# A change to a kernel

A Trainium2 kernel in raw Bass. Each change is traced through the code before it is run; then its result is given, and at the end why.

## The inputs

From the reference program:

~~~python
D_MODEL = 2048
BATCH = 1
SEQ = 256
DEPTH = 1
D_MIX = D_MODEL
NSA_HEADS = 8
NSA_KV_HEADS = 2
NSA_GROUP = NSA_HEADS // NSA_KV_HEADS
NSA_HEAD_DIM = 128
NSA_WIDTH = NSA_HEADS * NSA_HEAD_DIM
NSA_KV_WIDTH = NSA_KV_HEADS * NSA_HEAD_DIM
CMP_BLOCK = 32
CMP_STRIDE = 16
SLC_BLOCK = 64
SLC_TOP_N = 16
WINDOW = 512
SLC_QBLK = 64
WIN_QBLK = 128
RWKV_WIDTH = D_MIX - NSA_WIDTH
RWKV_HEAD_DIM = 64
RWKV_HEADS = RWKV_WIDTH // RWKV_HEAD_DIM
DECAY_LORA = 64
AAA_LORA = 64
SHIFT_COLS = 3 * RWKV_WIDTH + DECAY_LORA + AAA_LORA
NUM_BUCKETS = 32
MAX_DISTANCE = 1024
NORM_EPS = 1e-6
RWKV_GN_EPS = 64e-5
COL_Q = NSA_WIDTH
COL_KV = 6 * NSA_KV_WIDTH
COL_GATE = 3 * NSA_HEADS
COL_ZA = NSA_WIDTH
COL_ZB = RWKV_WIDTH
IN_COLS = COL_Q + COL_KV + COL_GATE + COL_ZA + SHIFT_COLS + COL_ZB
DEPTH_2 = 2
CHUNK = 64
Q_BLOCK = 128
N_MIXERS = 4
EPS = 1e-6
NEG_INF = -1e30
A_WIDTH = D_MODEL
A_HEADS = 16
A_HEAD_DIM = A_WIDTH // (2 * A_HEADS)
T5_BUCKETS = 32
T5_MAX_DIST = 128
B_HEADS = 4
def setup_inputs(seed=0):
    out = dict(first_inputs(seed))
    for name, value in second_inputs(seed + 1).items():
        if name != "x":
            out[name + "_2"] = value
    return out
def setup_inputs(seed=0):
    import zlib
    import numpy as np
    out = dict(_drawn_inputs(seed))
    spreads = {}
    factors = {'cmp_pos_k': 8.0,
     'rwkv_ln_b': 2.71,
     'a_qk_g_2': 5.78,
     'a_lambda_2': 5.82,
     'a_subln_g_2': 7.053,
     'b_gate_bias_2': 3.388,
     'b_out_g_2': 7.303}
    for name, (base, spread) in spreads.items():
        noise = np.random.default_rng([zlib.crc32(name.encode()), seed]).standard_normal(out[name].shape)
        drawn = base * np.exp(spread * noise) if base else spread * noise
        out[name] = __import__('jax').numpy.asarray(drawn.astype(out[name].dtype))
    for name, factor in factors.items():
        out[name] = (out[name] * factor).astype(out[name].dtype)
    return out
~~~

## The kernel

This version passes the check below. Parts that the changes do not touch are left out, as marked.

~~~python
import math
from contextlib import ExitStack
import numpy as np
import concourse.bass as bass
from concourse import mybir
F32 = mybir.dt.float32
F32R = mybir.dt.float32r
ACT = mybir.ActivationFunctionType
ALU = mybir.AluOpType
AX = mybir.AxisListType.X
P = 128
S = 256
NT = S // P
D = 2048
KT = D // P
PIECES = 4
HEAD, LATE = 4, 10
KP = KT // PIECES
NEG = -1e30
# ... lines 20 to 24 left out
T2_Q, T2_K, T2_G, T2_V = 0, 16, 32, 48
T3_Q, T3_K, T3_LR, T3_G, T3_V = 0, 8, 16, 32, 48
NCMP, OWN = 15, 7
CMP_BLOCK, CMP_STRIDE = 32, 16
NSA_H, DIFF_H = 8, 16
# ... lines 30 to 32 left out
K_ID, K_ONE, K_BLK, K_LOW, K_UP, K_UPI, K_LV1T, K_LV = 0, 128, 256, 384, 512, 640, 768, 896
# ... lines 34 to 50 left out
    for lv in range(5):
        b, j = 2 << lv, np.arange(LQ_W[lv])[None, :]
        col = j if lv < ODD else j // b * 2 * b + b + j % b
# ... lines 54 to 57 left out
    for tt in range(NT):
        end = np.arange(NCMP) * CMP_STRIDE + CMP_BLOCK - 1
# ... lines 60 to 62 left out
    return np.concatenate([np.asarray(c, np.float32) for c in cols], axis=1)
# ... lines 64 to 67 left out
    return np.concatenate([halves, whole], axis=1).astype(np.float32)
def half_sums(k, pe, n, rows, out, sq, first, last):
    at = K_WIN2 + 62 - 2 * n
# ... lines 71 to 85 left out
def view(ap, dims):
    return bass.AP(ap.tensor, ap.offset, [list(ap.ap[0])] + [list(d) for d in dims])
# ... lines 88 to 93 left out
def semaphores(nc, ctx, prefix, names):
    sems = [ctx.enter_context(nc.semaphore(f"{prefix}_{n}")) for n in names.split()]
    def clear():
        nums = sorted(s.num for s in sems)
        while nums:
            n = 1
            while n < len(nums) and nums[n] == nums[0] + n:
                n += 1
            nc.gpsimd.sem_clear(range(nums[0], nums[0] + n))
            nums = nums[n:]
    ctx.callback(clear)
    return sems
def sbuf(nc, ctx, name, shape, dt=F32):
    return ctx.enter_context(nc.sbuf_tensor(name, shape, dt))
RAW, RING, LEAD = 6, 4, 3
ODD = 2
CW = 256
# ... lines 111 to 128 left out
        kind, at, width = plan[c]
        k0, nk, c0, n = part(kind, width, q)
# ... lines 131 to 134 left out
def tiles(kind, col, n):
    return [(kind if WIDE else "T", (col + CW * j,), CW) for j in range(n)]
def one_tile(kind, col):
    return [(kind if WIDE else "T", (col,), P)]
def toks(col, n):
    if LONG:
        return [("V", (col + 2 * CW * j,), 2 * CW) for j in range(n // 2)]
    return [("tok", (col + CW * j,), CW) for j in range(n)]
class Gemm:
    def __init__(self, k, weights, plan, places, final, head=0):
        self.k, self.weights, self.following, self.head = k, weights, None, head
        self.chunks = [dict(kind=kind, width=width, dst=dst, after=after)
                       for (kind, _, width), (dst, after) in zip(plan, places, strict=True)]
        self.p0, self.c0 = k.pieces, k.chunks
# ... lines 149 to 155 left out
        self.starts, at = [], 0
        for c, _ in self.order:
# ... lines 158 to 160 left out
        self.units, self.sums, self.firsts, self.out = [], [], [], []
# ... lines 162 to 178 left out
    def end(self, c):
        return self.starts[self.last[c] + 1] if self.last[c] + 1 < self.n else self.slots
# ... lines 181 to 184 left out
        _, nk, _, n = part(self.chunks[c]["kind"], self.chunks[c]["width"], q)
        return nk * n
    def bank(self, c, u=0):
        return self.k.ps[:, c if 2 <= c < self.head else G_BANK + (self.units[c] + u) % 2, :]
    def free(self, pe, c, u=0):
        n = self.units[c] + u - 2
        if n >= 0 and not 2 <= c < self.head:
            pe.wait_ge(*self.k.released[n])
    def load(self, e, upto):
        k = self.k
        while self.loaded < min(upto, self.n):
            i = self.loaded
            p, m = self.p0 + i, self.elements(i)
            if p >= RAW:
                e.wait_ge(k.lo_made, p - RAW + 1)
            e.dma_start(k.raw[:, p % RAW, 0:m], self.weights[i, :, 0:m]).then_inc(k.raw_in[p % RAW], 16)
            self.loaded += 1
# ... lines 202 to 212 left out
    def piece(self, pe, i):
        k, p, (c, q) = self.k, self.p0 + i, self.order[i]
        spec = self.chunks[c]
        kind, w = spec["kind"], spec["width"]
        k0, nk, _, n = part(kind, w, q)
# ... lines 218 to 224 left out
        if kind == "V":
            for tt in range(NT):
                if q == 0 and tt:
                    self.free(pe, c, tt)
                ts, os = slice(tt * P, tt * P + P), self.bank(c, tt)
# ... lines 230 to 241 left out
        for kk in range(nk if kind != "V" else 0):
# ... lines 243 to 262 left out
            else:
                o = self.bank(c)
                for tt in range(NT):
# ... lines 266 to 268 left out
                    ts = slice(tt * P, tt * P + P)
# ... lines 270 to 274 left out
    def done(self, e, c, u=None):
        k, spec = self.k, self.chunks[c]
        if u == 0 and spec["kind"] == "V":
            e.wait_ge(k.tok_half, self.firsts[c] + 1)
        elif u is not None and spec["kind"] == "W":
            e.wait_ge(k.piece_used, self.p0 + self.first[c] + 2 * u + 2)
        else:
            e.wait_ge(k.piece_used, self.p0 + self.last[c] + 1)
    def pe(self, pe, first=0, upto=None):
        for i in range(first, self.n if upto is None else upto):
            yield from self.piece(pe, i)
    def act(self, act, evac, made=0, first=0, upto=None):
        return self.side(lambda g, i: g.hi(act, i), evac, made, first, upto)
    def dve(self, dve, evac, made=0, first=0, upto=None):
# ... lines 289 to 293 left out
        kind = self.chunks[c]["kind"]
# ... lines 295 to 297 left out
        elif i in self.last:
            evac(c, int(kind == "V"))
    def side(self, split, evac, made, first, upto):
        for i in range(first, self.n if upto is None else upto):
# ... lines 302 to 311 left out
            end = self.starts[i + 1] if i + 1 < self.n else self.slots
# ... lines 313 to 319 left out
def merged(slots, stages, at, s0=0):
    n = 0
    for s, _ in enumerate(slots, s0):
# ... lines 323 to 326 left out
def advance(steps, n):
    for _ in range(n):
        next(steps)
def drained(steps):
    for _ in steps:
        pass
def scaled_evac(k, g, dve, c, u):
    spec = g.chunks[c]
# ... lines 335 to 339 left out
    if spec["kind"] == "W":
        dst = spec["dst"][:, u, :]
# ... lines 342 to 349 left out
    k.nc.vector.tensor_tensor(spec["dst"], g.bank(c)[:, 0:nt * S].rearrange("p (j t) -> p j t", j=nt),
                              view(k.rsb[:, 0:1], [[0, nt], [1, S]]), ALU.mult).then_inc(k.evac_d, 1)
def token_evac(k, g, act, c, u):
    spec = g.chunks[c]
# ... lines 354 to 364 left out
def woven(slots, stages, at, s0=0):
    n = 0
    for s, _ in enumerate(slots, s0):
# ... lines 368 to 372 left out
NSA_A, NSA_WAIT = 5, 60
def nsa_slots(at):
    now = at[FINISHED] + NSA_WAIT
# ... lines 376 to 379 left out
    for _ in range(NSA_H):
# ... lines 381 to 383 left out
class SparseMixer:
# ... lines 385 to 394 left out
        self.sc = ar[:, 0:2304].rearrange("p (b r n) -> p b r n", b=3, r=2)
# ... lines 396 to 398 left out
        self.bias_a = ar[:, 8192:8192 + NSA_A * 3 * P].rearrange("p (h n) -> p h n", h=NSA_A)
        self.bias_b = room[:, 2304:2304 + (NSA_H - NSA_A) * 3 * P].rearrange("p (h n) -> p h n", h=NSA_H - NSA_A)
# ... lines 401 to 413 left out
    def table(self, h):
        return self.bias_a[:, h, :] if h < NSA_A else self.bias_b[:, h - NSA_A, :]
    def loads(self, sp, g, done):
# ... lines 417 to 425 left out
        parts_a = toeplitz_parts(k, sp, self.bias_a, 0, NSA_A, self.bi)
        parts_b = toeplitz_parts(k, sp, self.bias_b, NSA_A, NSA_H - NSA_A, self.bi)
# ... lines 428 to 432 left out
    def pe_stages(self, pe):
        k = self.k
        ident = k.con[:, K_ID:K_ID + P]
# ... lines 436 to 442 left out
        def turned(n):
            pe.wait_ge(self.hr, 2)
            pe.transpose(k.ps[:, 4 + n, 256:256 + 2 * NCMP], self.hidt[self.own[n], :],
                         ident[self.own[n], self.own[n]]).then_inc(self.hd, 1)
# ... lines 447 to 462 left out
        def turn(h):
            pe.wait_ge(self.nrm, 4 * h + 4)
            if h:
                pe.wait_ge(self.pte, h)
            for br in range(2):
                for b in range(3):
                    mm = pe.transpose(k.ps[:, 2 + br, b * P:(b + 1) * P],
                                      self.sc[:, h % 3, br, b * P:(b + 1) * P], ident)
            mm.then_inc(self.tpd, 1)
# ... lines 472 to 487 left out
        for tt in range(NT):
# ... lines 489 to 515 left out
        for tt in range(NT):
# ... lines 517 to 547 left out
    def act_stages(self, act):
        k, nc = self.k, self.k.nc
        def exps(h):
            act.wait_ge(self.nm2, 2 * h + 2)
            for br in range(2):
                for tt in range(NT):
                    rows = slice(P, 3 * P) if tt else slice(0, P)
# ... lines 555 to 567 left out
        for tt in range(NT):
# ... lines 569 to 624 left out
    def dve_stages(self, dve):
# ... lines 626 to 628 left out
        def before(h):
# ... lines 630 to 636 left out
            for tt in range(NT):
                rows = slice(P, 3 * P) if tt else slice(0, P)
                nc.vector.tensor_reduce(st[:, h, 0, :, tt], self.sc[:, h % 3, :, rows], AX, ALU.max,
                                        negate=True).then_inc(self.nm2, 1)
        def after(h):
# ... lines 642 to 647 left out
            for br in range(2):
                for tt in range(NT):
                    rows = slice(P, 3 * P) if tt else slice(0, P)
# ... lines 651 to 659 left out
        for n, (t, row) in enumerate(((T_KC, B_POSK), (T_VC, B_POSV))):
# ... lines 661 to 671 left out
        for tt, n in enumerate((OWN, NCMP)):
# ... lines 673 to 698 left out
        for tt in range(NT):
# ... lines 700 to 746 left out
def first_plan():
    def rows(base, hh):
        return tiles("W", C_ZA + (8 + base + 4 * hh) * P, 2)
    out = one_tile("T", C_ZA + 32 * P)
# ... lines 751 to 765 left out
def stage_slots(g):
    end = g.end
    at = [end(0) + 14, end(0) + 17, end(0) + 22]
    for hh in range(2):
        c = R_RVK + 6 * hh
        now = max(at[-1] + 2, end(c) + 2)
        at.append(now)
        waits = (end(c + 1), 0, 0, 0, end(c + 2), end(c + 3), 0, 0, 0, end(c + 4), 0, 0, 0, end(c + 5), 0, 0, 0)
        for after, gap in zip(waits, PREPARE_GAPS[hh]):
# ... lines 775 to 780 left out
        for _ in range(4):
# ... lines 782 to 786 left out
def first_layer(k, a, g, xt, following):
    nc = k.nc
    con = k.con
    ident, one, blk = (con[:, c:c + P] for c in (K_ID, K_ONE, K_BLK))
# ... lines 791 to 795 left out
    pre, va, vb = ar[0:16, 6936:7064], ar[0:81, 7064:7192], ar[0:B_END, 7192:7320]
# ... lines 797 to 802 left out
    rows = k.proj[:, 62:64, :].rearrange("p j t -> p (j t)")
# ... lines 804 to 828 left out
    def tok(t, ch, u, par):
        at = ch * 512 + u * P + 64 * par
# ... lines 831 to 865 left out
    def bank(par, y):
        return k.ps[:, 2 * par + y, :]
    def side_bank(par):
        return k.ps[:, 4 + par, :]
    at = stage_slots(g)
    late = nsa_slots(at)
    with ExitStack() as ctx:
# ... lines 873 to 880 left out
        tr, gd, tp, hi, lo, sq, ms, rt, rs, dg, bc, tr2, vec, rb, rbc = semaphores(
# ... lines 882 to 899 left out
        def spread_out(pe, done):
            for u in range(4):
                rows = slice(32 * u, 32 * u + 32)
# ... lines 903 to 1468 left out
        with nc.Block(no_gpsimd_drain=True) as block:
# ... lines 1470 to 1491 left out
            def _(pool):
                nc.gpsimd.memset(tn[32:33, :], NEG).then_inc(neg, 1)
                def load(dst, src, sem, n):
                    pool.dma_start(dst, src).then_inc(sem, 16)
                    n[0] += 16
                row = 0
                for nm, n in VA_ROWS[1:]:
                    src = a[nm][0]
                    src = src.rearrange("h d -> (h d)") if nm == "rwkv_r_k" else src
# ... lines 1501 to 1543 left out
            def _(pe):
# ... lines 1545 to 1555 left out
                pe.transpose(k.ps[:, 5, 0:16], pre, ident[0:16, 0:16]).then_inc(tr, 1)
                steps = chained(g.pe(pe), following.pe(pe, 0, PIECES))
                for kt in range(KT):
# ... lines 1559 to 1568 left out
                    mm.then_inc(tp, 1)
                merged(woven(steps, pe_stages(pe), at, 2 * KP), sparse.pe_stages(pe), late, 2 * KP)
            @block.scalar
            def _(act):
                act.wait_ge(gd, 1)
                nc.scalar.activation(warm, k.va[:, 0:1], ACT.Copy)
                for kt in range(KT):
                    act.wait_ge(tp, kt + 1)
# ... lines 1577 to 1588 left out
                steps = chained(g.act(act, lambda c, u: token_evac(k, g, act, c, u), RAW),
# ... lines 1590 to 1592 left out
            def _(dve):
# ... lines 1594 to 1606 left out
                nc.vector.tensor_scalar(st[:, 1, :], st[:, 0, :], 1.0 / D, EPS, ALU.mult, ALU.add).then_inc(ms, 1)
# ... lines 1608 to 1613 left out
                def evac(c, u):
                    if c == 0:
                        dve.wait_ge(bc, 1)
                        nc.vector.tensor_copy(k.rsb[:], k.ps[:, 0, 0:S]).then_inc(rs, 1)
                        dve.wait_ge(rs, 2)
                    scaled_evac(k, g, dve, c, u)
                steps = chained(g.dve(dve, evac, RAW), following.dve(dve, None, LEAD, 0, PIECES))
                merged(woven(steps, dve_stages(dve), at), sparse.dve_stages(dve), late)
def split_high(k, act, tiles, source, done):
    n = tiles.stop - tiles.start
    k.nc.scalar.activation(k.rounded[:, tiles, :], k.proj[:, source:source + n, :], ACT.Copy).then_inc(done, 1)
def split_low(k, dve, tiles, source, made, count, done):
    n = tiles.stop - tiles.start
    dve.wait_ge(made, count)
    k.nc.vector.tensor_tensor(k.rounded[:, source:source + n, :], k.proj[:, source:source + n, :],
                              k.rounded[:, tiles, :].bitcast(F32), ALU.subtract).then_inc(done, 1)
# ... lines 1630 to 1636 stand in the diff
    return (tiles("T", 0, HEAD) + tiles("W", HEAD * CW, 16 - HEAD) + toks(2 * D, 8) + tiles("W", 3 * D, 8))
def second_places(tile_rooms, tok_rooms):
    return tile_rooms(T2_Q, 16) + tok_rooms(T2_V, 16, 8) + tile_rooms(T2_G, 8)
QUADS = 4
def second_slots(g):
    end = g.end
    at = [g.starts[LATE] + 12]
    for m in range(QUADS):
        first = max(at[-1], end(2 * m + 1) + 2)
        at += [first, first + 7]
    at.append(end(7) + 16)
# ... lines 1648 to 1650 left out
    now = end(15) + 15
# ... lines 1652 to 1654 left out
    for _ in range(QUADS):
# ... lines 1656 to 1658 left out
    for _ in range(DIFF_H + 1):
# ... lines 1660 to 1662 left out
        now = max(now, end(D_G + n) + 2)
        at.append(now)
    return at + [now + 6]
def second_layer(k, a, g1, g2, g3, yg, xtok):
    nc = k.nc
    ident = k.con[:, K_ID:K_ID + P]
    one = k.con[:, K_ONE:K_ONE + P]
    xt = k.xt
    last = len(g1.chunks) - 1
    with ExitStack() as ctx:
        ar = k.arena
        sq = ar[:, 4096:5120].rearrange("p (n t) -> p n t", n=2)
        acc = ar[:, 5120:6144].rearrange("p (n t) -> p n t", n=2)
        rsy, ms = ar[:, 9984:10240], sbuf(nc, ctx, "t1_ms", [P, S])
        mst = sbuf(nc, ctx, "t1_mst", [P, NT])
        xin, sqd, acd, ssd, msd, rtd, rsd, tm, tp, xd, hd, ld, s2, a2, b2, m2, q2, r2 = semaphores(
# ... lines 1679 to 1686 stand in the diff
        eps = sbuf(nc, ctx, "df_eps", [P, 1])
        sc = ar[:, 8448:9984].rearrange("p (a b n) -> p a b n", a=2, b=2)
        st = sbuf(nc, ctx, "df_st", [P, 2, 3, 2, NT])
# ... lines 1690 to 1697 left out
        (bi, bm, li, ch, sp2, rcd, l1, l2, l3, l4, sqd2, ssd2, rnd, rsd2, xn, sco, pre, nm2, exd, rc2, at1, att, tpd, pte, pvd, sqo, sso,
         epd, rto, od, sg, oo) = semaphores(
            nc, ctx, "df",
            "bi bm li ch sp2 rcd l1 l2 l3 l4 sqd ssd rnd rsd xn sco pre nm2 exd rc2 at1 att tpd pte pvd sqo sso epd rto od sg oo")
        rows = (slice(0, P), slice(P, 3 * P))
        at = second_slots(g2)
# ... lines 1704 to 1711 stand in the diff
            for u in range(4):
                mm = half_sums(k, pe, i, 32, k.ps[32 * u:32 * u + 32, f, 0:S], dsq4[:, u * S:(u + 1) * S],
                               i == 0, i == QUADS - 1)
            mm.then_inc(ssd2, 1)
        def spread(pe, m):
# ... lines 1717 to 1721 left out
            for u in range(4):
                rows = slice(32 * u, 32 * u + 32)
                mm = pe.matmul(k.ps[:, 2 + u, 0:S], chosen[rows, i * P:i * P + P], rnq[rows, :], start=True, stop=True)
            mm.then_inc(sp2, 1)
        def pe_stages(pe):
# ... lines 1727 to 1741 left out
                yield
            for i in range(DIFF_H + 1):
                h = i - 1
# ... lines 1745 to 1751 stand in the diff
                        o = k.ps[:, t, :]
                        pe.matmul(o[:, 0:P], q[:, 0:P], key[:, 0:P], start=True, stop=True)
                        mm = pe.matmul(o[:, P:3 * P], q[:, P:S], key, start=True, stop=True)
                    mm.then_inc(sco, 1)
                yield
                if i:
                    pe.wait_ge(att, 2 * h + 2)
                    for b in range(3):
                        mm = pe.transpose(k.ps[:, 2, b * P:(b + 1) * P], sc[:, h % 2, 0, b * P:(b + 1) * P], ident)
# ... lines 1761 to 1763 left out
                if i:
                    pe.wait_ge(pte, h + 1)
                    pe.wait_ge(k.evac_a, k.evacs[g2.c0 + D_V + h // V_HEADS + 1][0])
# ... lines 1767 to 1783 left out
        def act_stages(act):
# ... lines 1785 to 1787 left out
            for m in range(2 * QUADS):
                act.wait_ge(k.evac_d, k.evacs[g2.c0 + 2 * m + 2][1])
# ... lines 1790 to 1805 left out
            for i in range(DIFF_H + 1):
                h = i - 1
                yield
                if i:
                    act.wait_ge(tpd, h + 1)
                    nc.scalar.activation(pt, k.ps[:, 2, 0:3 * P], ACT.Copy).then_inc(pte, 1)
# ... lines 1812 to 1833 left out
            for n in range(8):
                act.wait_ge(k.evac_d, k.evacs[g2.c0 + D_G + n + 1][1])
# ... lines 1836 to 1844 left out
        def dve_stages(dve):
# ... lines 1846 to 1849 left out
            dve.wait_ge(li, 16)
            nc.vector.tensor_tensor(lp, lv4[:, 0:4:2, :], lv4[:, 1:4:2, :], ALU.mult).then_inc(l1, 1)
            dve.wait_ge(l1, 4)
            nc.vector.tensor_reduce(ls[:, 0:2], lp, AX, ALU.add).then_inc(l2, 1)
# ... lines 1854 to 1857 left out
            nc.vector.tensor_scalar(ls[:, 3:4], ls[:, 2:3], lam_init, None, ALU.add).then_inc(l4, 1)
            def roots(f):
# ... lines 1860 to 1862 left out
                nc.vector.tensor_scalar(rnq, k.ps[:, f, 0:S], 1.0 / 64, EPS, ALU.mult, ALU.add).then_inc(rnd, 1)
# ... lines 1864 to 1884 left out
                yield
            for i in range(DIFF_H + 1):
                h = i - 1
# ... lines 1888 to 1900 stand in the diff
                yield
                yield
                yield
                if i < DIFF_H:
                    s2_, st2 = sc[:, i % 2], st[:, i % 2]
# ... lines 1906 to 1910 left out
                    for tt in range(NT):
                        nc.vector.tensor_scalar(s2_[:, 1, rows[tt]], s2_[:, 1, rows[tt]], st2[:, 2, 1, tt:tt + 1], None,
# ... lines 1913 to 1927 left out
            for n in range(8):
                dve.wait_ge(sg, n + 1)
                dve.wait_ge(od, 2 * n + 2)
                z2 = k.proj[:, T2_G + 2 * n:T2_G + 2 * n + 2, :]
                nc.vector.tensor_tensor(z2, z2, k.proj[:, T2_Q + 2 * n:T2_Q + 2 * n + 2, :], ALU.mult).then_inc(oo, 1)
                if n:
                    split_low(k, dve, slice(2 * n - 2, 2 * n), T2_G + 2 * n - 2, k.o2_hi, n, k.o2_lo)
                yield
            split_low(k, dve, slice(14, 16), T2_G + 14, k.o2_hi, 8, k.o2_lo)
            yield
# ... lines 1938 to 1957 stand in the diff
                for c in range(last):
                    pool.wait_ge(sqd, c + 1)
                    if c == 0:
# ... lines 1961 to 1963 left out
                    nc.gpsimd.tensor_tensor(acc[:, 0], acc[:, 0], sq[:, c % 2], ALU.add).then_inc(acd, 1)
                for n in range(8):
# ... lines 1966 to 1970 left out
                    nc.gpsimd.tensor_tensor(acc[:, 1], acc[:, 1], sq[:, n % 2], ALU.add).then_inc(a2, 1)
                for u in range(4):
                    rows, at0 = slice(32 * u, 32 * u + 32), K_ID + 32 * u
                    if u:
                        pool.wait_ge(ch, u)
                    else:
# ... lines 1977 to 1987 stand in the diff
                    wide = g1.chunks[c]["kind"] == "W"
                    if wide and u == 0:
                        return
                    if wide:
                        act.wait_ge(k.tile_sum, g1.sums[c] + 2)
                        raw = yg[:, 2 * c:2 * c + 2, :].rearrange("p j t -> p (j t)")
                    else:
                        g1.done(act, c)
                        raw = g1.bank(c)
                    if c >= 2:
                        act.wait_ge(acd, c - 1)
                    nc.scalar.activation(sq[:, c % 2], raw, ACT.Square).then_inc(sqd, 1)
                    if wide:
                        act.wait_ge(sqd, c + 1)
                    for n in range(2):
                        j = 2 * c + n
                        m = nc.scalar.activation(yg[:, j, :], raw[:, n * S:(n + 1) * S], ACT.Copy,
                                                 scale=k.vb[:, B_POST + j:B_POST + j + 1])
                    m.then_inc(k.evac_a, 1)
                drained(g1.act(act, evac, PIECES + LEAD, PIECES))
                act.wait_ge(msd, 1)
                nc.scalar.activation(rsy[:], ms[:], ACT.Sqrt).then_inc(rtd, 1)
                steps = chained(g2.act(act, lambda c, u: token_evac(k, g2, act, c, u), LEAD),
# ... lines 2011 to 2018 left out
                for n in range(8):
                    act.wait_ge(xd, n + 1)
# ... lines 2021 to 2032 left out
            def _(dve):
                def evac(c, u):
                    if g1.chunks[c]["kind"] == "W":
                        g1.done(dve, c, u)
                        o = g1.bank(c, u)
                        nc.vector.tensor_reduce(yg[:, 2 * c + u, :], halves(o), AX, ALU.add).then_inc(k.tile_sum, 1)
                drained(g1.dve(dve, evac, PIECES + LEAD, PIECES))
                dve.wait_ge(ssd, 1)
                nc.vector.tensor_scalar(ms[:], k.ps[:, 5, 0:S], 1.0 / D, EPS, ALU.mult, ALU.add).then_inc(msd, 1)
# ... lines 2042 to 2044 left out
                steps = chained(g2.dve(dve, lambda c, u: scaled_evac(k, g2, dve, c, u), LEAD),
                                g3.dve(dve, None, LEAD, 0, PIECES))
                def scaled(n):
                    y2 = yg[:, 2 * n:2 * n + 2, :]
                    nc.vector.tensor_tensor(y2, y2, view(rsy[:, 0:1], [[0, 2], [1, S]]), ALU.mult).then_inc(tm, 1)
                def low(n):
                    for kt in (2 * n, 2 * n + 1):
                        dve.wait_ge(hd, kt + 1)
                        nc.vector.scalar_tensor_tensor(out=xt[:, kt, S:2 * S], in0=k.xT[:, kt, :],
# ... lines 2054 to 2066 stand in the diff
                    if n >= 2:
                        advance(steps, g2.starts[n - 1] - g2.starts[n - 2])
                advance(steps, late - g2.starts[6])
                norm_means(k, dve, b2, ms, mst, m2)
                norm_scales(k, dve, q2, r2)
                merged(steps, dve_stages(dve), at, late)
            @block.tensor
            def _(pe):
# ... lines 2075 to 2119 stand in the diff
def norm_sums(k, pe, acc, done):
    one = k.con[:, K_ONE:K_ONE + P]
    for h in range(2):
        pe.matmul(k.ps[:, 5, 0:S], one, acc[:, h * S:(h + 1) * S], start=(h == 0), stop=(h == 1))
    for tt in range(NT):
# ... lines 2125 to 2127 left out
    mm.then_inc(done, 1)
def norm_means(k, dve, summed, ms, mst, done):
    dve.wait_ge(summed, 1)
    k.nc.vector.tensor_scalar(ms[:], k.ps[:, 5, 0:S], 1.0 / D, EPS, ALU.mult, ALU.add)
    k.nc.vector.tensor_scalar(mst[:], k.ps[:, 4, 0:NT], 1.0 / D, EPS, ALU.mult, ALU.add).then_inc(done, 1)
def norm_roots(k, act, means, ms, mst, done):
    act.wait_ge(means, 1)
    k.nc.scalar.activation(k.rsb[:], ms[:], ACT.Sqrt)
    k.nc.scalar.activation(k.rst[:], mst[:], ACT.Sqrt).then_inc(done, 1)
def norm_scales(k, dve, roots, done):
    dve.wait_ge(roots, 1)
    k.nc.vector.reciprocal(k.rsb[:], k.rsb[:])
    k.nc.vector.reciprocal(k.rst[:], k.rst[:]).then_inc(done, 1)
    dve.wait_ge(done, 1)
def third_plan():
    return one_tile("T", 6160 - P) + tiles("W", 0, 8) + toks(2048, 8) + tiles("W", 4096, 8)
# ... lines 2144 to 2148 left out
def third_slots(g):
    end = g.end
    now = end(0) + 20
    at = [now]
# ... lines 2153 to 2156 left out
        now = max(now + gap, end(c) + 2)
        at.append(now)
    for h in range(GLA_H):
        now = max(now + 4, end(gla_values(h)) + 3)
# ... lines 2161 to 2163 left out
        now = max(now, end(GLA_G + n) + 2)
# ... lines 2165 to 2167 left out
def third_layer(k, a, g1, g2, g3):
# ... lines 2169 to 2172 left out
    H, DK, DV, CH = GLA_H, GLA_DK, GLA_DV, GLA_CHUNK
# ... lines 2174 to 2184 left out
    at = third_slots(g2)
    lead = g2.starts[PIECES + 1]
    with ExitStack() as ctx:
# ... lines 2188 to 2194 left out
        sc = ar[:, 8192:8192 + H * (S + P)].rearrange("p (h t) -> p h t", h=H)
        hd, ld, s2, a2, b2, m2, q2, r2, hf = semaphores(nc, ctx, "t2", "hd ld s2 a2 b2 m2 q2 r2 hf")
        (wz, wi, gz, zd, ab, ea, ln, mn, cs_, td, ce, ek, lz, ls, le, lf, kf, qf, scd, sce, out_d, sqo, sso, mso,
         rto, rso, y1, sg, y2) = semaphores(
            nc, ctx, "gl",
            "wz wi gz zd ab ea ln mn cs td ce ek lz ls le lf kf qf scd sce out sqo sso mso rto rso y1 sg y2")
        def pe_stages(pe):
            pe.wait_ge(wi, 16)
            pe.wait_ge(k.evac_d, k.evacs[g2.c0 + 1][1])
# ... lines 2204 to 2259 left out
        def dve_stages(dve):
# ... lines 2261 to 2316 left out
            def copies(h):
                dve.wait_ge(scd, h + 1)
                if h == 0:
                    dve.wait_ge(lz, 3)
                for rows, lo, hi in ((slice(0, 64), 0, S + P), (slice(64, P), CH, S), (slice(64, P), S + CH, S + P)):
                    nc.vector.tensor_copy(sc[rows, h, lo:hi], k.ps[rows, h % 2, lo:hi]).then_inc(sce, 1)
# ... lines 2323 to 2409 left out
        def added(e, c):
            if g1.chunks[c]["kind"] == "W":
                e.wait_ge(k.tile_sum, g1.sums[c] + 2)
            else:
                e.wait_ge(k.evac_d, k.evacs[g1.c0 + c + 1][1])
        with nc.Block(no_gpsimd_drain=True) as block:
# ... lines 2416 to 2423 left out
            def _(pool):
                nc.gpsimd.memset(wg, 0.0).then_inc(wz, 1)
                for n in range(8):
# ... lines 2427 to 2431 left out
                    nc.gpsimd.tensor_tensor(acc[:], acc[:], sq[:, n % 2], ALU.add).then_inc(a2, 1)
            @block.scalar
            def _(act):
# ... lines 2435 to 2444 left out
                def evac(c, u):
                    if c and not u:
                        high(c - 1)
                        square(c - 1)
                drained(g1.act(act, evac, PIECES + LEAD, PIECES))
                high(last)
                steps = chained(g2.act(act, lambda c, u: token_evac(k, g2, act, c, u), LEAD),
# ... lines 2452 to 2458 left out
            def _(dve):
# ... lines 2460 to 2466 left out
                def evac(c, u):
                    g1.done(dve, c, u)
                    if g1.chunks[c]["kind"] == "W":
                        xj, o = k.xT[:, 2 * c + u, :], g1.bank(c, u)
                        nc.vector.tensor_tensor(xj, o[:, 0:S], xj, ALU.add).then_inc(hf, 1)
                        dve.wait_ge(hf, g1.sums[c] - g1.sums[0] + u + 1)
                        nc.vector.tensor_tensor(xj, o[:, S:2 * S], xj, ALU.add).then_inc(k.tile_sum, 1)
                    else:
                        x2 = k.xT[:, 2 * c:2 * c + 2, :]
                        nc.vector.tensor_tensor(x2, g1.bank(c).rearrange("p (j t) -> p j t", j=2), x2,
                                                ALU.add).then_inc(k.evac_d, 1)
                    if c and not u:
                        low(c - 1)
                drained(g1.dve(dve, evac, PIECES + LEAD, PIECES))
                low(last)
                steps = chained(g2.dve(dve, lambda c, u: scaled_evac(k, g2, dve, c, u), LEAD),
# ... lines 2483 to 2488 left out
            def _(pe):
# ... lines 2490 to 2492 left out
                g2.reads(ready, lambda kt: xt[:, kt, 0:S], lambda kt: xt[:, kt, S:2 * S])
# ... lines 2494 to 2498 left out
                drained(g1.pe(pe, PIECES))
                steps = chained(g2.pe(pe), g3.pe(pe, 0, PIECES))
                advance(steps, lead)
                pe.wait_ge(a2, 8)
                norm_sums(k, pe, acc, b2)
                merged(steps, pe_stages(pe), at, lead)
# ... lines 2505 to 2583 stand in the diff
    drained(toeplitz_parts(k, e, dst, h0, heads, sem))
def toeplitz_parts(k, e, dst, h0, heads, sem):
    row = k.rows_dram.shape[1] * 384
    for p0 in range(0, P, SKEW):
        at = k.rows_dram.offset + h0 * 384 + P - 1 - p0
        src = bass.AP(k.rows_dram.tensor, at, [[row - 1, SKEW], [384, heads], [1, S]])
# ... lines 2590 to 2595 stand in the diff
    n = 2 * CMP_BLOCK * 2 * NCMP
    return (room[:, 0:n].rearrange("p (n l b) -> p n l b", n=2, l=CMP_BLOCK),
            room[0:32 + 2 * NCMP, 2048:2048 + P])
def program(nc, a, out):
    k = Kernel()
    k.nc = nc
    k.chunks = k.pieces = k.sums = k.firsts = 0
    k.evacs, k.released = [(0, 0)], []
    with ExitStack() as ctx:
        k.raw = sbuf(nc, ctx, "w_raw", [P, RAW, PIECE])
        base = -(-nc.sbuf_base // 32) * 32
        k.proj = sbuf(nc, ctx, "proj", [P, 64, S])
        k.rounded = nc.alloc_sbuf_tensor_at("proj_rounded", [P, 64, S], F32R, offset=base)
        k.con = sbuf(nc, ctx, "con", [P, K_END])
# ... lines 2610 to 2613 left out
        k.ps = ctx.enter_context(nc.psum_tensor("ps", [P, 8, 512], F32))
        k.rows_dram = nc.dram_tensor("bias_rows_dram", [SKEW, NSA_H + DIFF_H, 384], F32, kind="Internal").ap()
        k.rows_out, k.w1_in, k.hi_made, k.lo_made, k.piece_used, k.evac_a, k.evac_d = (
            ctx.enter_context(nc.semaphore(n)) for n in
            ("rows_out", "w1_in", "hi_made", "lo_made", "piece_used", "evac_a", "evac_d"))
        k.tile_sum, k.tok_first, k.tok_half = (
            ctx.enter_context(nc.semaphore(n)) for n in ("tile_sum", "tok_first", "tok_half"))
        k.va_in, k.vb_in, k.tab_in, k.half_done = (
            ctx.enter_context(nc.semaphore(n)) for n in ("va_in", "vb_in", "tab_in", "half_done"))
        k.raw_in = [ctx.enter_context(nc.semaphore(f"raw_in{i}")) for i in range(RAW)]
        k.o1_hi, k.o1_lo, k.o1_yhi, k.o1_ylo, k.o2_hi, k.o2_lo, k.o3_hi, k.o3_lo = (
            ctx.enter_context(nc.semaphore(n)) for n in ("o1_hi", "o1_lo", "o1_yhi", "o1_ylo", "o2_hi", "o2_lo", "o3_hi", "o3_lo"))
# ... lines 2626 to 2628 left out
        k.arena = sbuf(nc, ctx, "arena", [P, 10240])
        k.xT = k.arena[:, 0:KT * S].rearrange("p (j t) -> p j t", j=KT)
        def tile_rooms(t0, n, after=None):
# ... lines 2632 to 2638 left out
        def by_kind(c):
            return "act" if c["kind"] in ("tok", "V") else "dve"
        in1 = Gemm(k, a["w_in"], first_plan(), first_places(k, tile_rooms, one_room, tok_rooms), by_kind)
        out1 = Gemm(k, a["w_out"], out_plan(), tile_rooms(T_Y, 8), lambda c: "act")
        in2 = Gemm(k, a["a_w_in_2"], second_plan(), second_places(tile_rooms, tok_rooms), by_kind, HEAD)
        out2 = Gemm(k, a["a_w_out_2"], out_plan(), tile_rooms(T_Y, 8), lambda c: None if c["kind"] == "W" else "dve")
        in3 = Gemm(k, a["b_w_in_2"], third_plan(), third_places(tile_rooms, one_room, tok_rooms), by_kind)
        out3 = Gemm(k, a["b_w_out_2"], last_plan(), [(None, None)] * len(last_plan()), lambda c: "dve")
        for g, then in zip((in1, out1, in2, out2, in3), (out1, in2, out2, in3, out3)):
            g.following = then
        first_layer(k, a, in1, k.xt, out1)
# ... lines 2650 to 2656 stand in the diff
        "a_w_in_2", "a_qk_g_2", "a_lambda_2", "a_subln_g_2", "a_w_out_2", "b_w_in_2", "b_w_gate_2",
        "b_gate_bias_2", "b_out_g_2", "b_w_out_2"]
def kernel(**inputs):
    import concourse.bacc as bacc
    from concourse.bass_utils import run_bass_kernel_spmd
    nc = bacc.Bacc("TRN2", target_bir_lowering=False, num_devices=1)
    arrays, args = {}, {}
    given = {n: inputs[n] for n in _INS}
    for name, plan, head in (("w_in", first_plan(), 0), ("w_out", out_plan(), 0), ("a_w_in_2", second_plan(), HEAD),
# ... lines 2666 to 2677 stand in the diff
~~~

## The check

Each version is built for the chip and then run in the instruction-level simulator with its race detector on. The run must end, and the outputs must be finite and agree with the reference within bounds. A version can fail by a data race, a semaphore race, a deadlock, NaN or inf, wrong values, a read of memory that it has not written, or a refusal by the build. The simulator fills memory that was never written with NaN and refuses most reads of bytes that still belong to an earlier tile.

## Change 1, to the kernel above

~~~diff
--- before.py
+++ after.py
@@ -1630,7 +1630,7 @@
 OUT1_HIGH = (slice(0, 4), slice(4, 8), slice(8, 12), slice(44, 48))
 def first_high(kt):
     return OUT1_HIGH[kt // 4].start + kt % 4
-DIFF_A = 10
+DIFF_A = 7
 D_V, V_HEADS = 16, 4 if LONG else 2
 D_G = D_V + DIFF_H // V_HEADS
 def second_plan():
@@ -1679,8 +1679,8 @@
             nc, ctx, "t1", "xin sqd acd ssd msd rtd rsd tm tp xd hd ld s2 a2 b2 m2 q2 r2")
         v = k.proj[:, T2_V:T2_V + 16, :].rearrange("p j t -> p (j t)").rearrange("p (t n) -> p t n", t=NT)
         lam_init = 0.8 - 0.6 * math.exp(0.0)
-        bias_a = k.proj[:, T2_G:T2_G + 15, :].rearrange("p j t -> p (j t)").rearrange("p (h n) -> p h n", h=DIFF_A)
-        lv = k.proj[:, T2_G + 15, :]
+        bias_a = k.proj[:, T2_G:T2_G + DIFF_A, :]
+        lv = k.proj[:, T2_G + 8, :]
         bias_b = ar[:, 6144:8448].rearrange("p (h n) -> p h n", h=DIFF_H - DIFF_A)
         gq, gs = sbuf(nc, ctx, "df_gq", [P, 2]), sbuf(nc, ctx, "df_gs", [P, 1])
         ls = sbuf(nc, ctx, "df_ls", [P, 4])
@@ -1704,8 +1704,6 @@
         late = g2.starts[LATE]
         def table(h):
             return bias_a[:, h, :] if h < DIFF_A else bias_b[:, h - DIFF_A, :]
-        def turned(n):
-            return g2.bank(0) if n == 0 else k.ps[:, (0, 2, 3, 0, 1, 4, 0, 1)[n], :]
         def sums(pe, m):
             f, i = m // QUADS, m % QUADS
             pe.wait_ge(sqd2, m + 1)
@@ -1745,7 +1743,7 @@
                 if i < DIFF_H:
                     pe.wait_ge(xn, 2 * QUADS)
                     if i:
-                        pe.wait_ge(pre, i)
+                        pe.wait_ge(pre, 2 * i)
                     for t in range(2):
                         ps_ = slice(64 * t, 64 * t + 64)
                         q, key = k.proj[ps_, T2_Q + i, :], k.proj[ps_, T2_K + i, :]
@@ -1888,13 +1886,15 @@
                 if i < DIFF_H:
                     dve.wait_ge(sco, i + 1)
                     if i == 0:
-                        dve.wait_ge(bm, 4)
+                        dve.wait_ge(bm, 2)
                     if i >= 2:
                         dve.wait_ge(tpd, i - 1)
-                    nc.vector.tensor_tensor(sc[:, i % 2], k.ps[:, 0:2, 0:3 * P],
-                                            view(table(i)[:, 0:1], [[0, 2], [1, 3 * P]]), ALU.add).then_inc(pre, 1)
-                    dve.wait_ge(pre, i + 1)
                     for tt in range(NT):
+                        nc.vector.tensor_tensor(sc[:, i % 2, :, rows[tt]], k.ps[:, 0:2, rows[tt]],
+                                                view(table(i)[:, P - P * tt:P - P * tt + 1], [[0, 2], [1, P + P * tt]]),
+                                                ALU.add).then_inc(pre, 1)
+                    for tt in range(NT):
+                        dve.wait_ge(pre, 2 * i + tt + 1)
                         nc.vector.tensor_reduce(st[:, i % 2, 0, :, tt], sc[:, i % 2, :, rows[tt]], AX, ALU.max,
                                                 negate=True).then_inc(nm2, 1)
                 yield
@@ -1938,20 +1938,18 @@
         with nc.Block(no_gpsimd_drain=True) as block:
             @block.sync
             def _(sp):
-                sp.dma_start(xtok, a["x"][0].rearrange("(t p) n -> p t n", p=P)).then_inc(xin, 16)
+                sp.dma_start(k.xT[:], a["x_turned"]).then_inc(xin, 16)
+                sp.dma_start(lv[:], a["a_lambda_2"][0].rearrange("a b -> (a b)").partition_broadcast(P)).then_inc(li, 16)
+                parts_a = skewed_parts(k, sp, bias_a, NSA_H, DIFF_A, bi)
+                parts_b = skewed_parts(k, sp, bias_b, NSA_H + DIFF_A, DIFF_H - DIFF_A, bi)
+                for c in range(P // SKEW):
+                    g1.load(sp, PIECES + RAW + 2 * c + 3)
+                    next(parts_a)
+                    g1.load(sp, PIECES + RAW + 2 * c + 4)
+                    next(parts_b)
                 g1.load(sp, g1.n)
-                g2.load(sp, RAW + LEAD - 1)
-                sp.wait_ge(tp, 8)
-                sp.dma_start(lv[:], a["a_lambda_2"][0].rearrange("a b -> (a b)").partition_broadcast(P)).then_inc(li, 16)
-                parts_a = toeplitz_parts(k, sp, bias_a, NSA_H, DIFF_A, bi)
-                parts_b = toeplitz_parts(k, sp, bias_b[:], NSA_H + DIFF_A, DIFF_H - DIFF_A, bi)
-                for c in range(P // SKEW):
-                    next(parts_a)
-                    g2.load(sp, RAW + PIECES * (2 * c + 1))
-                    next(parts_b)
-                    g2.load(sp, RAW + PIECES * (2 * c + 2))
                 g2.load(sp, g2.n)
-                sp.wait_ge(bi, 2 * SKEW_DONE)
+                sp.wait_ge(bi, 16 * 2 * (P // SKEW))
                 g3.load(sp, PIECES + RAW)
             @block.gpsimd
             def _(pool):
@@ -1977,11 +1975,10 @@
                         pool.wait_ge(a2, 8)
                     nc.gpsimd.tensor_copy(chosen[rows, :].rearrange("p (a b) -> p a b", a=2 * QUADS),
                                           view(k.con[rows, at0:at0 + 1], [[1, 2 * QUADS], [0, 64]])).then_inc(ch, 1)
-                pool.wait_ge(bi, 2 * SKEW_DONE)
-                for part in (bias_a, bias_b[:]):
-                    nc.gpsimd.memset(part[0:64, :, 64:P], NEG).then_inc(bm, 1)
-                    nc.gpsimd.memset(part[0:64, :, 5 * 64:3 * P], NEG).then_inc(bm, 1)
-                pool.wait_ge(bm, 4)
+                pool.wait_ge(bi, 16 * 2 * (P // SKEW))
+                for part in (bias_a, bias_b):
+                    nc.gpsimd.memset(part[0:64, :, 3 * 64:S], NEG).then_inc(bm, 1)
+                pool.wait_ge(bm, 2)
             @block.scalar
             def _(act):
                 def evac(c, u):
@@ -2054,13 +2051,12 @@
                                                        scalar=k.vb[:, B_N0 + kt:B_N0 + kt + 1],
                                                        in1=xt[:, kt, 0:S].bitcast(F32),
                                                        op0=ALU.mult, op1=ALU.subtract).then_inc(ld, 1)
+                dve.wait_ge(xin, 16)
                 scaled(0)
                 for n in range(8):
                     dve.wait_ge(tm, n + 1)
-                    dve.wait_ge(tp, n + 1)
-                    nc.vector.tensor_tensor(k.xT[:, 2 * n:2 * n + 2, :],
-                                            turned(n).rearrange("p (j t) -> p j t", j=2),
-                                            yg[:, 2 * n:2 * n + 2, :], ALU.add).then_inc(xd, 1)
+                    x2 = k.xT[:, 2 * n:2 * n + 2, :]
+                    nc.vector.tensor_tensor(x2, x2, yg[:, 2 * n:2 * n + 2, :], ALU.add).then_inc(xd, 1)
                     if n < 7:
                         scaled(n + 1)
                     low(n)
@@ -2075,45 +2071,24 @@
                 def ready(pe, c, kt):
                     if c == 0:
                         pe.wait_ge(ld, kt + 1)
-                    elif c < HEAD and kt == 0 and c >= 2:
-                        pe.wait_ge(xd, c)
                 g2.reads(ready, lambda kt: xt[:, kt, 0:S], lambda kt: xt[:, kt, S:2 * S])
                 def ready_out(pe, c, kt):
                     if c == 0 and kt % 2 == 0:
                         pe.wait_ge(k.o2_lo, kt // 2 + 1)
                 g3.reads(ready_out, lambda kt: k.rounded[:, T2_Q + kt, :],
                          lambda kt: k.rounded[:, T2_G + kt, :])
-                def turn(n):
-                    if n == 0:
-                        pe.wait_ge(xin, 16)
-                        g2.free(pe, 0)
-                    if n >= 6:
-                        pe.wait_ge(xd, n - 2)
-                    for u in range(2):
-                        for tt in range(NT):
-                            kt = 2 * n + u
-                            mm = pe.transpose(turned(n)[:, u * S + tt * P:u * S + (tt + 1) * P],
-                                              xtok[:, tt, kt * P:(kt + 1) * P], ident)
-                    mm.then_inc(tp, 1)
                 steps = g1.pe(pe, PIECES)
                 advance(steps, g1.starts[g1.n - 1] - g1.starts[PIECES])
                 pe.wait_ge(acd, last)
                 for h in range(2):
                     pe.matmul(k.ps[:, 5, 0:S], one, acc[:, 0, h * S:(h + 1) * S], start=(h == 0), stop=False)
                 drained(steps)
-                turn(0)
                 pe.wait_ge(sqd, last + 1)
                 for h in range(2):
                     mm = pe.matmul(k.ps[:, 5, 0:S], one, sq[:, last % 2, h * S:(h + 1) * S], start=False, stop=(h == 1))
                 mm.then_inc(ssd, 1)
-                for n in range(1, 6):
-                    turn(n)
                 steps = chained(g2.pe(pe), g3.pe(pe, 0, PIECES))
-                advance(steps, g2.starts[4])
-                turn(6)
-                advance(steps, g2.starts[5] - g2.starts[4])
-                turn(7)
-                advance(steps, late - g2.starts[5])
+                advance(steps, late)
                 pe.wait_ge(a2, 8)
                 norm_sums(k, pe, acc[:, 1], b2)
                 merged(steps, pe_stages(pe), at, late)
@@ -2505,79 +2480,38 @@
 def out_plan():
     return tiles("T", 0, 1) + tiles("W", CW, 7)
 def last_plan():
-    return [("tok", (0,), CW)] + toks(CW, 6) + [("tok", (7 * CW,), CW)]
+    return tiles("T", 0, 7) + one_tile("T", 7 * CW) + one_tile("T", 7 * CW + P)
 def last_projection(k, g, out):
     nc = k.nc
-    ident = k.con[:, K_ID:K_ID + P]
-    xtok = k.arena[:, 4096:8192].rearrange("p (t n) -> p t n", t=NT)
-    parts, at = [], 0
-    for c, spec in enumerate(g.chunks):
-        if spec["kind"] == "V":
-            parts += [(c, tt, slice(tt, tt + 1), at, 2 * CW) for tt in range(NT)]
-        else:
-            parts.append((c, 0, slice(0, NT), at, CW))
-        at += spec["width"]
-    turns = (1, 3, 5) if len(g.chunks) == 8 else (1, 2, 3)
-    stage = k.arena[:, 8192:9216].rearrange("p (b n) -> p b n", b=2)
+    rooms, at = [], 0
+    for spec in g.chunks:
+        rooms.append(slice(at, at + spec["width"] // P))
+        at += spec["width"] // P
     with ExitStack() as ctx:
-        tp, tc, st0, st1 = semaphores(nc, ctx, "t3", "tp tc st0 st1")
-        stored = (st0, st1)
+        stored, = semaphores(nc, ctx, "t3", "stored")
         with nc.Block(no_gpsimd_drain=True) as block:
             @block.sync
             def _(sp):
-                for n, (c, tt, ts, col, w) in enumerate(parts):
+                for c, js in enumerate(rooms):
                     g.load(sp, g.last[c] + 3 + RAW)
-                    sp.wait_ge(*k.released[g.units[c] + tt])
-                    o = out.rearrange("(t p) n -> p t n", p=P)[:, ts, col:col + w]
-                    sp.dma_start(o, stage[:, n % 2].rearrange("p (t n) -> p t n", n=w)).then_inc(stored[n % 2], 16)
-                for par in range(2):
-                    sp.wait_ge(stored[par], 16 * len(parts[par::2]))
+                    sp.wait_ge(k.evac_d, k.evacs[g.c0 + c + 1][1])
+                    sp.dma_start(out[:, js, :], k.xT[:, js, :]).then_inc(stored, 16)
+                sp.wait_ge(stored, 16 * len(rooms))
             @block.scalar
             def _(act):
-                def copies(q):
-                    for tt in range(NT):
-                        n = 2 * q + tt
-                        act.wait_ge(tp, n + 1)
-                        nc.scalar.activation(xtok[:, tt, q * 512:(q + 1) * 512], k.ps[:, n % 6, :],
-                                             ACT.Copy).then_inc(tc, 1)
-                def evac(c, u):
-                    if c in turns and (g.chunks[c]["kind"] != "V" or u):
-                        copies(turns.index(c) + 1)
-                copies(0)
-                drained(g.act(act, evac, PIECES + LEAD, PIECES))
+                drained(g.act(act, lambda c, u: None, PIECES + LEAD, PIECES))
             @block.vector
             def _(dve):
                 def evac(c, u):
-                    n = next(i for i, x in enumerate(parts) if x[0] == c and (x[1] == u or g.chunks[c]["kind"] != "V"))
-                    _, _, ts, col, w = parts[n]
-                    g.done(dve, c, u)
-                    dve.wait_ge(tc, 2 * ((col + w - 1) // 512) + 2)
-                    if n >= 2:
-                        dve.wait_ge(stored[n % 2], 16 * (n // 2))
-                    nc.vector.tensor_tensor(stage[:, n % 2].rearrange("p (t n) -> p t n", n=w),
-                                            g.bank(c, u).rearrange("p (t n) -> p t n", n=w),
-                                            xtok[:, ts, col:col + w],
-                                            ALU.add).then_inc(k.evac_d if u or w == CW else k.tok_first, 1)
+                    x2 = k.xT[:, rooms[c], :]
+                    n = rooms[c].stop - rooms[c].start
+                    g.done(dve, c)
+                    nc.vector.tensor_tensor(x2, g.bank(c)[:, 0:n * S].rearrange("p (j t) -> p j t", j=n), x2,
+                                            ALU.add).then_inc(k.evac_d, 1)
                 drained(g.dve(dve, evac, PIECES + LEAD, PIECES))
             @block.tensor
             def _(pe):
-                def turn(q):
-                    for tt in range(NT):
-                        n = 2 * q + tt
-                        if n >= 6:
-                            pe.wait_ge(tc, n - 5)
-                        for u in range(4):
-                            mm = pe.transpose(k.ps[:, n % 6, u * P:(u + 1) * P], k.xT[:, 4 * q + u, tt * P:(tt + 1) * P],
-                                              ident)
-                        mm.then_inc(tp, 1)
-                steps = g.pe(pe, PIECES)
-                turn(0)
-                now = g.starts[PIECES]
-                for q, c in enumerate(turns, 1):
-                    advance(steps, g.end(c) - now)
-                    now = g.end(c)
-                    turn(q)
-                drained(steps)
+                drained(g.pe(pe, PIECES))
 SKEW = 16
 SKEW_DONE = 16 * 2 * (P // SKEW)
 def toeplitz(k, e, dst, h0, heads, sem):
@@ -2590,6 +2524,13 @@
         own = bass.AP(k.rows_dram.tensor, at + P, [[row - 1, SKEW], [384, heads], [1, P]])
         e.dma_start(dst[p0:p0 + SKEW, :, P:3 * P], src).then_inc(sem, 16)
         e.dma_start(dst[p0:p0 + SKEW, :, 0:P], own).then_inc(sem, 16)
+        yield
+def skewed_parts(k, e, dst, h0, heads, sem):
+    row = k.rows_dram.shape[1] * 384
+    for p0 in range(0, P, SKEW):
+        at = k.rows_dram.offset + h0 * 384 + P - 1 - p0
+        src = bass.AP(k.rows_dram.tensor, at, [[row - 1, SKEW], [384, heads], [1, S]])
+        e.dma_start(dst[p0:p0 + SKEW, :, :], src).then_inc(sem, 16)
         yield
 def compression_rooms(k):
     room = k.proj[:, T_FEAT + 8:T_FEAT + 24, :].rearrange("p j t -> p (j t)")
@@ -2650,7 +2591,7 @@
         xtok = k.proj[:, T_FEAT + 8:T_FEAT + 24, :].rearrange("p j t -> p (j t)").rearrange("p (t n) -> p t n", t=NT)
         second_layer(k, a, out1, in2, out2, k.proj[:, T_Y:T_Y + 16, :], xtok)
         third_layer(k, a, out2, in3, out3)
-        last_projection(k, out3, out[0])
+        last_projection(k, out3, out)
 _INS = ["x", "pre_norm_g", "w_in", "rel_bias_table", "cmp_pos_k", "cmp_pos_v", "cmp_k_w1", "cmp_k_w2",
         "cmp_v_w1", "cmp_v_w2", "rwkv_mu", "rwkv_w0", "rwkv_w2", "rwkv_a0", "rwkv_a2", "rwkv_k_k",
         "rwkv_k_a", "rwkv_r_k", "rwkv_ln_w", "rwkv_ln_b", "w_out", "post_norm_g", "norm_g_2", "rel_bias_2",
@@ -2666,12 +2607,13 @@
                              ("a_w_out_2", out_plan(), 0), ("b_w_in_2", third_plan(), 0),
                              ("b_w_out_2", last_plan(), 0)):
         given[name] = arranged(np.asarray(inputs[name])[0], plan, head)
+    given["x_turned"] = np.asarray(inputs["x"])[0].T.reshape(KT, P, S).transpose(1, 0, 2)
     given["constants"], given["buckets"], given["selectors"] = constants(), bucket_tables(), selectors()
     for name, value in given.items():
         v = np.ascontiguousarray(value)
         arrays[f"in_{name}"] = v
         args[name] = nc.dram_tensor(f"in_{name}", v.shape, mybir.dt.from_np(v.dtype), kind="ExternalInput").ap()
-    out = nc.dram_tensor("out_0", (1, S, D), F32, kind="ExternalOutput").ap()
+    out = nc.dram_tensor("out_0", (P, KT, S), F32, kind="ExternalOutput").ap()
     program(nc, args, out)
     r = run_bass_kernel_spmd(nc, [arrays], core_ids=[0])
-    return r.results[0]["out_0"]
+    return np.ascontiguousarray(np.asarray(r.results[0]["out_0"]).transpose(2, 1, 0)).reshape(1, S, D)
~~~

### Trace

**Step 1, inventory.**
- DIFF_A 10 to 7. `bias_a` becomes proj tiles 32..38, `lv` tile 40. `bias_b` keeps ar 6144:8448, now 9 heads.
- `turned` goes, and PE's wait on `pre` becomes 2i.
- DVE bias add is split per `tt`; `bm` 4 to 2.
- sync: `x_turned` goes straight into k.xT on `xin`. `lv` is issued at the block's start and the skewed tables between the g1 loads, with no `tp` wait. `bi` total is 256.
- gpsimd: one memset per table part, columns 192:256.
- DVE: `xin` wait, in-place residual add. PE: `turn`, the `xd` wait and all `tp` increments go.
- Last projection: "T" chunks, add into xT, stores on `stored`.
- `skewed_parts`, the `x_turned` input, `out` as (P, KT, S), and a host transpose.

**Step 2, shapes of the tables.** `bias_a` is [P, 7, 256]. `bias_b` is 2304 / 9 = 256 columns per head. Head 6 uses bias_a index 6, head 7 uses bias_b index 0, head 15 index 8. The DMA starts are h0 = 8 with 7 heads and h0 = 15 with 9 heads, ending at row head 24 = NSA_H + DIFF_H. The largest column is 127 + 255 = 382 < 384, so the source stays in its row.

**Step 3, table contents.** Old: columns P:3P hold r[127-p+n] for n in 0..255, and columns 0:P hold r[255-p+n]. So the old first block equals columns 128:256 of the skewed table. New tt=0 view: start 128, length 128, into sc columns 0:128. tt=1: start 0, length 256, into 128:384. Values match. Old masks were 64:128 of the own block and 320:384. Both are new columns 192:256, which is `3 * 64:S`. The single memset covers both, on partitions 0:64.

**Step 4, counts.** `bi`: 8 + 8 DMAs at 16 each = 256; both waits ask 16*2*8 = 256, the full total, so no partial completion can satisfy them. `bm`: two memsets, wait 2. `pre`: i=0 gives 1, 2, and the reduces wait 1 and 2. i=7 gives 15, 16, with waits 15 and 16. i=15 ends at 32. PE before scores of head i waits 2i, so both reads of banks 0 and 1 for head i-1 are complete before it writes them. `nm2` still gets two per head.

**Step 5, operands.** `k.ps[:, 0:2, rows[tt]]` is one PSUM input, [P, 2, 128 or 256]; the other is an SBUF view with a zero step. The output is fp32 SBUF. Legal. The outer tuple `rows` is what dve_stages already used for its reduces.

**Step 6, are tiles 32..38 and 40 free at the start of out1?** The old code waited `tp` 8 before writing 32..46. Highs of out1 sit in 0:12 and 44:48, and the new tables end at 38 with lv at 40, clear of 44:48. T_Y, T_FEAT and the low tiles are in left-out lines. The old xtok was a 16-tile block loaded at this same point with no wait, so that block is free then. Waiting for all eight turns before loading bias_a suggests the block overlaps 32..46. Off 0:12 and 44:48, with 16 tiles each for low, y and xtok, the placement xtok 28:44, y 48:64, low 12:28 fits. Tables and lv then fall inside the block. This is inferred and not closed by a printed line.

**Step 7, arena at the start.** k.xT is ar 0:4096, sq and acc 4096:6144, bias_b 6144:8448, sc 8448:9984, rsy 9984:10240. No overlap among the printed names. The first layer's arena users lie in the previous Block. Temporaries of lines 1690 to 1697 are not printed.

**Step 8, gates over tables.** Gate chunk n evacuates into tiles 32+2n and 33+2n, now killing heads 2n and 2n+1; formerly chunk 1 reached head 2 and chunk 2 head 3. So heads 3, 4 and 5 must be added sooner than before. Does the schedule allow it? Heads start some slots after `end(15) + 15`, and eight V chunks of width CW precede the first gate. Head h+1's stage consumes V chunk h // 2, so heads progress across the V chunks. Head 5 must be added before gate 2's evacuation, head 6 before gate 3's. The increments in 1656 to 1662 are left out. With 17 head stages over the V and gate slots, heads 0..6 plausibly fall before the first gate. Both accesses are on DVE, and DVE's own waits on `pre` follow the bias adds, so what is left to settle is that the adds come first in program order. lv in tile 40 is read at the start of dve_stages, before gate 4.

**Step 9, removed `tp` and `xd` waits.** `tp` was waited by sync and DVE, both removed. The `xd` wait guarded banks 2 and 3 against `turned`, which no longer exists; head chunks 2 and 3 now have those banks to themselves. Bank 5: the stop matmul's `ssd` precedes the DVE read, and `norm_sums` waits a2 8, behind xd, tm and the root. PE advances `late` slots in total, the same sum as starts[4], then starts[5] - starts[4], then late - starts[5].

**Step 10, residual.** DVE waits `xin` 16 before `scaled(0)`; then xT[2n:2n+2] += yg follows `tm` n+1. `low(n)` waits `hd`. The x_turned layout, T.reshape(KT, P, S).transpose(1, 0, 2), gives [p, kt, s] with d = 128kt + p, as the projection rows expect.

**Step 11, sync queue.** The g1 loads go up to 4+6+14+4 = 28, then g1.n, then all of g2. Each waits only `lo_made`, which DVE raises. DVE's `xin` and `li` DMAs are issued first, and the table DMAs sit between g1 loads with no waits. Could pool's wait on `bi` block g1's pieces? It comes after `acd` and `a2` work, so no cycle.

**Step 12, last projection.** Widths 7*256 + 128 + 128 = 2048; rooms end at 14, 15, 16. The first chunk is still CW wide, as in out_plan, whose kind "T" followed the same prefetch of PIECES. Narrow "T" chunks already open the in1 and in3 plans. Chunk 7 reads bank columns 0:256 with j=1. Each chunk increments evac_d once, with "dve" as its owner. The store waits that count. Nine stores give 144, and the final wait asks 144. sync's load to last[c]+9 pieces needs lo_made last+3, which is independent of stores. The output transpose (2, 1, 0) restores s, kt, p.

**Step 13, weighing.** Counts, shapes, masks and layouts agree. The riskiest new access is the unguarded early DMA into proj 32..38 and 40. The old wait on `tp` 8 and the unguarded xtok load support it, but no printed line settles it. Next comes gate evacuation over heads 3 to 6, which rests on unseen slots; a fault there would show as wrong values. The forecast is a pass.

Verdict before the run: it passes the check (chance of passing: 82 in 100).

### Result

The version passed the check. It also gave the right result on a Trainium2 chip.

## Why change 1 passed

A near version failed with a data race:

~~~text
RaceCondition: Single-core race (core 0)
READ(proj_rounded_49) without proper synchronization with prior op WRITE(proj) that updates df_li to 16, but this READ only waited on df_li >= 0. The prior op is SDMA packets on HWDGE queue of SP (qSPDynamicHW) engines 0,1,2,3,4,5,6,7,8,9,10,11,12,13,14,15 (#185 on engine 0).
Prior Instruction I-7545 :  SP DMACopy out=[dt.float32@proj_set+12032:[[16384, 128], [1, 256]]] in=[dt.float32@in_a_lambda_2_set:[[0, 128], [1, 256]]] queue=qSPDynamicHW mode=Copy oob_is_err=True cce_op=AluOpType.bypass single_packet=False ant_dge_precooked=True  update:S[df_li]+=16
[cut]
~~~

From that version to this one:

~~~diff
--- before.py
+++ after.py
@@ -1681,5 +1681,5 @@
         lam_init = 0.8 - 0.6 * math.exp(0.0)
         bias_a = k.proj[:, T2_G:T2_G + DIFF_A, :]
-        lv = k.proj[:, T2_G + 15, :]
+        lv = k.proj[:, T2_G + 8, :]
         bias_b = ar[:, 6144:8448].rearrange("p (h n) -> p h n", h=DIFF_H - DIFF_A)
         gq, gs = sbuf(nc, ctx, "df_gq", [P, 2]), sbuf(nc, ctx, "df_gs", [P, 1])
~~~

The riskiest edit is the early DMA of `lv` and the tables. The old code held them behind `sp.wait_ge(tp, 8)`. Each of the eight `turn` calls raised `tp` by one, and all of them came after out1's matmuls on PE. Now sync issues `lv` at the block's start and the tables between out1's loads, while out1 still reads its high tiles.

`first_high` and `OUT1_HIGH` put those highs in tiles 0 to 11 and 44 to 47. `DIFF_A = 7` ends `bias_a` at tile 38. `lv = k.proj[:, T2_G + 8, :]` uses tile 40. Neither range meets the highs.

The near version kept `T2_G + 15`, which is 32 + 15 = 47. Its message gives the write at `proj_set+12032`, and 12032 / 256 = 47, which is `first_high(15)`. The racing read is of `proj_rounded`, the aliased view, and waited only on `df_li >= 0`. It is likely an out1 matmul reading its last high tile; the message does not name the reader.

The rule comes from the code and the message: a DMA with no wait may write only tiles that no engine instruction still reads and nothing still writes. In the kernel before the change `tp` protected tile 47. Placement protects it now.

The trace in hindsight. The forecast was right. Step 6 decided it: it set tables 32 to 38 and `lv` at 40 against highs 0:12 and 44:48, though it never tested tile 47, the old place of `lv`. Its placement of xtok, low and y tiles was a guess over left-out lines; the clean run settles that the early DMAs race with nothing.

Step 8 is false by omission in "heads 3, 4 and 5 must be added sooner than before": head 6 began at column 6 * 384 = 2304, in gate chunk 4, and now lies in tile 38, chunk 3, so it is sooner too. Step 8 also relied on slots in left-out lines and called the order plausible; the pass settles that doubt. Step 7 left unprinted temporaries open, which the run also settles.

To carry over. When a DMA loses the wait that held it behind a phase's end, list the tiles that phase still reads or writes, through aliased views such as `proj_rounded` too, and compare every destination tile number with them, small side buffers like `lv` included.
